# A change to a kernel

A Trainium2 kernel in raw Bass. Each change is traced through the code before it is run; then its result is given, and at the end why.

## The inputs

From the reference program:

~~~python
D_MODEL = 2048
BATCH = 1
SEQ = 512
DEPTH = 2
DEC_BATCH = 8
DEC_SEQ = 1
PAST_LEN = 2048
PAGE_SIZE = 128
HEAD_DIM = 128
H_A = D_MODEL // (2 * HEAD_DIM)
G_A = 2
R_A = H_A // G_A
CMP_BLOCK = 32
CMP_HID = 256
SEL_BLOCK = 64
N_SEL = 16
WINDOW = 512
H_B = D_MODEL // (2 * HEAD_DIM)
G_B = 2
R_B = H_B // G_B
H_IDX = 16
D_IDX = 128
TOPK_MAX = 256
D_CONV = D_MODEL
CONV_W = 3
N_BUCKETS = 32
REL_MAX_DIST = 1024
Q_BLOCK = 128
RMS_EPS = 1e-6
NEG = -1e30
SEL_FORCE = 1e4
N_ATT = (DEPTH + 1) // 2
N_CONV = DEPTH // 2
ATT_SPLIT = (H_A * HEAD_DIM,) + (G_A * HEAD_DIM,) * 6 + (3 * H_A, H_A * HEAD_DIM, H_B * HEAD_DIM, G_B * HEAD_DIM, G_B * HEAD_DIM, H_IDX * D_IDX, H_IDX, D_IDX, H_B * HEAD_DIM)
P_ATT = sum(ATT_SPLIT)
D_ATT_OUT = (H_A + H_B) * HEAD_DIM
kernel_name = 'hybrid_nsa_dsa_shortconv_decoder_step'
~~~

The reference program's inputs, by name, type and shape:

~~~text
x_prompt: float32 [1, 512, 2048]
x_sample: float32 [8, 1, 2048]
cache_nsa_cmp_k: float32 [1, 160, 128, 2, 128]
cache_nsa_cmp_v: float32 [1, 160, 128, 2, 128]
cache_nsa_slc_k: float32 [1, 160, 128, 2, 128]
cache_nsa_slc_v: float32 [1, 160, 128, 2, 128]
state_nsa_win_k: float32 [1, 8, 512, 2, 128]
state_nsa_win_v: float32 [1, 8, 512, 2, 128]
cache_dsa_k: float32 [1, 160, 128, 2, 128]
cache_dsa_v: float32 [1, 160, 128, 2, 128]
cache_dsa_idx_k: float32 [1, 160, 128, 128]
state_conv: float32 [1, 8, 2, 2048]
page_table: int32 [8, 16]
c_prompt: float32 [1, 2048]
c_sample: float32 [8, 2048]
w_ada: float32 [2, 2048, 6144]
b_ada: float32 [2, 6144]
norm_g: float32 [2, 2048]
rel_bias: float32 [32, 16]
w_in_att: float32 [1, 2048, 8360]
w_out_att: float32 [1, 2048, 2048]
cmp_pe_k: float32 [1, 32, 128]
cmp_w1_k: float32 [1, 4096, 256]
cmp_w2_k: float32 [1, 256, 128]
cmp_pe_v: float32 [1, 32, 128]
cmp_w1_v: float32 [1, 4096, 256]
cmp_w2_v: float32 [1, 256, 128]
w_in_conv: float32 [1, 2048, 8192]
conv_w: float32 [1, 3, 2048]
conv_b: float32 [1, 2048]
w_out_conv: float32 [1, 2048, 2048]
final_norm_g: float32 [2048]
~~~

## The kernel

This version passes the check below. Parts that the changes do not touch are left out, as marked.

~~~python
from contextlib import ExitStack, contextmanager
import concourse.bass as bass
from concourse import mybir
F32 = mybir.dt.float32
F32R = mybir.dt.float32r
I32 = mybir.dt.int32
ALU = mybir.AluOpType
ACT = mybir.ActivationFunctionType
AX = mybir.AxisListType.X
P = 128
D = 2048
KT = D // P
T = 512
TT = T // P
NS = 8
# ... lines 16 to 18 left out
G = 2
NH = 8
NI = 16
PAST = 2048
PG = 16
NPOOL = 160
WIN = 512
# ... lines 26 to 46 left out
class Kernel:
# ... lines 48 to 53 left out
    def sem(self, name):
        handle = self.nc.alloc_semaphore(name=f"{name}_{self.stages}")
        if self.stages:
            self.stage_sems.append(handle)
        return handle
# ... lines 59 to 75 left out
        return self.nc.dram_tensor(name, shape, F32, kind="Internal").ap()
def stage_load(k):
    nc, ps = k.nc, k.psum
    loaded, table_in = k.sem("ld_loaded"), k.sem("ld_table")
    turned, kept = k.sem("ld_turned"), k.sem("ld_kept")
# ... lines 81 to 161 left out
def stage_ada(k, layer):
    nc, ps = k.nc, k.psum
    rows_kept, turned, kept = (k.sem(f"ada_{n}") for n in ("rows_kept", "turned", "kept"))
    r = k.ring
    with ExitStack() as ctx:
        rows = k.sb(f"ada_rows{layer}", [C9, 2, 512], ctx=ctx)
        with nc.Block() as block:
# ... lines 169 to 199 left out
            def _(dve):
                with dve.Fori(0, 6) as j:
                    for c in range(2):
                        dve.wait_ge(turned, j * 2 + (c + 1))
                        dve.tensor_tensor(k.adaT[:, bass.ds(j * 8 + c * 4, 4), :], ps[:, 2 + c, 0:4 * C9].rearrange("p (f c) -> p f c", c=C9),
                                          k.vT[:, bass.ds(j * 8 + (layer * 48 + c * 4), 4)].unsqueeze(2).broadcast_to([P, 4, C9]), ALU.add).then_inc(kept, 1)
                dve.wait_ge(kept, 14)
    k.ring += 48
def stage_norm(k, layer):
    nc, ps = k.nc, k.psum
    sq_done, sum_mm, step, root, scaled, high, fin = (k.sem(f"nm_{n}") for n in ("square", "sum", "step", "root", "scaled", "high", "fin"))
    with ExitStack() as ctx:
# ... lines 212 to 217 left out
        hp = k.sb(f"nm_hp{layer}", [P, 4, T], ctx=ctx)
        with nc.Block() as block:
            @block.scalar
            def _(act):
                with act.Fori(0, KT // 2) as j:
                    for b in range(2):
                        act.wait_ge(sum_mm, j * 2 + (b + 1))
                        nc.scalar.activation(sq[:, b, :], k.xT[:, bass.ds(j * 2 + b, 1), :].rearrange("p o c -> p (o c)"), ACT.Square).then_inc(sq_done, 1)
# ... lines 226 to 229 left out
                for kt in range(KT):
                    act.wait_ge(scaled, kt + 1)
                    nc.scalar.activation(k.hh[:, kt, 0:T], hp[:, kt % 4, :], ACT.Identity, bias=k.adaT[:, kt, 0:1]).then_inc(high, 1)
# ... lines 233 to 243 left out
            def _(dve):
# ... lines 245 to 254 left out
                if layer < 2:
                    dve.scalar_tensor_tensor(out=ab[:, :, :], in0=k.adaT[:, KT:2 * KT, :], scalar=1.0,
                                             in1=k.vT[:, 96 + layer * KT:96 + (layer + 1) * KT].unsqueeze(2).broadcast_to([P, KT, C9]), op0=ALU.add, op1=ALU.mult)
                dve.wait_ge(root, 1)
                dve.wait_ge(step, then(dve.reciprocal(t[:, :], rs[:, :])))
                dve.wait_ge(step, then(dve.tensor_tensor(rs[:, :], t[:, :], t[:, :], ALU.mult)))
                dve.wait_ge(step, then(dve.tensor_tensor(rs[:, :], rs[:, :], v[:, :], ALU.mult)))
                dve.wait_ge(step, then(dve.tensor_scalar(rs[:, :], rs[:, :], -0.5, 1.5, ALU.mult, ALU.add)))
# ... lines 263 to 268 left out
                def scale(kt):
                    dve.scalar_tensor_tensor(out=hp[:, kt % 4, :], in0=k.xT[:, kt, 0:T], scalar=ab[:, kt, 0:1], in1=rs[:, 0:T], op0=ALU.mult, op1=ALU.mult).then_inc(scaled, 1)
                def low(kt):
                    dve.wait_ge(high, kt + 1)
                    dve.scalar_tensor_tensor(out=k.hl[:, kt, 0:T], in0=hp[:, kt % 4, :], scalar=k.adaT[:, kt, 0:1], in1=k.hh[:, kt, 0:T].bitcast(F32), op0=ALU.add, op1=ALU.subtract).then_inc(fin, 1)
# ... lines 274 to 282 left out
                dve.tensor_tensor(hs[:, :, :], hs[:, :, :], k.adaT[:, 0:KT, 1:C9], ALU.add).then_inc(scaled, 1)
                dve.wait_ge(high, KT + 1)
                dve.tensor_tensor(k.hl[:, :, T:TC], hs[:, :, :], k.hh[:, :, T:TC].bitcast(F32), ALU.subtract).then_inc(fin, 1)
                dve.wait_ge(fin, KT + 1)
class Split:
    def __init__(self, k):
        self.k, self.r = k, k.ring
        self.high, self.used = k.sem("sp_high"), k.sem("sp_used")
    def hi(self, act, s, j4):
        k, n = self.k, self.r + s
        act.wait_ge(k.w_in[n % 4], j4 * 4 + 16 * (n // 4 + 1))
        act.wait_ge(self.used, j4 + (s + 1))
        act.activation(k.wh[:, s % 2, :], k.w[:, n % 4, :], ACT.Copy).then_inc(self.high, 1)
    def lo(self, dve, s, j4):
# ... lines 297 to 307 stand in the diff
        mm.then_inc(self.used, 1)
def stage_project(k):
# ... lines 310 to 316 stand in the diff
    with ExitStack() as ctx:
        out = k.sb("pj_out", [P, 4, TC], ctx=ctx)
        with nc.Block() as block:
            @block.sync
            def _(sp):
                def load(n, slot, col):
                    sp.wait_ge(k.w_free, n + 1)
                    sp.dma_start(k.w[:, slot, :].rearrange("p (a n) -> p a n", n=P), k.i["w_in_att"][0, :, col].rearrange("(a p) n -> p a n", p=P)).then_inc(k.w_in[slot], 16)
                for first, col, count in RUNS:
                    with sp.Fori(0, count // 4) as j:
                        for s in range(4):
                            load(j * 4 + (r + first + s), (r + first + s) % 4, bass.ds(j * 512 + (col + s * P), P))
# ... lines 329 to 334 left out
                sp.dma_start(wg[:, :, WI_ROW:P], k.i["w_in_att"][0, :, WI_COL:WI_COL + NI].rearrange("(a p) n -> p a n", p=P)).then_inc(gate_w_in, 16)
            @block.tensor
            def _(pe):
                pe.sem_inc(kept_a, 4)
                pe.sem_inc(kept_v, 4)
                pe.sem_inc(sp_.used, 2)
                def tile(s, j4):
                    pe.wait_ge(kept_a, j4 + (s + 1))
                    pe.wait_ge(kept_v, j4 + (s + 1))
                    sp_.matmuls(pe, s, j4, (s % 4) * 2)
                with pe.Fori(0, rounds) as j:
                    for s in range(4):
                        tile(s, j * 4)
                for s in range(4 * rounds, NTILES):
                    tile(s, 0)
            @block.scalar
            def _(act):
                def step(s, j4, first=False, last=False):
                    if not last:
                        sp_.hi(act, s + 1, j4)
                    act.wait_ge(sp_.used, j4 + (s + 3))
# ... lines 356 to 361 stand in the diff
                with act.Fori(1, rounds) as j:
                    for s in range(4):
                        step(s, j * 4)
                for s in range(4 * rounds, NTILES):
# ... lines 366 to 371 stand in the diff
                    if not last:
                        sp_.lo(dve, s + 1, j4)
                    dve.wait_ge(sp_.used, j4 + (s + 3))
                    if not first:
                        dve.wait_ge(stored[s % 4], j4 * 4 + 16 * (s // 4))
                    dve.tensor_copy(out[:, s % 4, HC:TC], ps[:, (s % 4) * 2 + 1, 0:HC]).then_inc(kept_v, 1)
                sp_.lo(dve, 0, 0)
                for s in range(4):
                    step(s, 0, first=True)
                with dve.Fori(1, rounds) as j:
                    for s in range(4):
# ... lines 383 to 386 left out
            def _(pool):
                def store(s, j4, tile):
                    pool.wait_ge(kept_a, j4 + (s + 5))
                    pool.wait_ge(kept_v, j4 + (s + 5))
                    pool.dma_start(tile, out[:, s % 4, :]).then_inc(stored[s % 4], 16)
                with pool.Fori(0, rounds) as j:
                    for s in range(4):
                        store(s, j * 4, k.proj[bass.ds(j * 4 + s, 1)].rearrange("o p c -> (o p) c"))
                for s in range(4 * rounds, NTILES):
                    store(s, 0, k.proj[s])
                for s in range(4):
                    pool.wait_ge(stored[s], 16 * len(range(s, NTILES, 4)))
# ... lines 399 to 405 stand in the diff
        rows = k.sb("rw_rows", [P, 2, TT, 256], ctx=ctx)
        rows_s = k.sb("rw_rows_s", [NS, 2, 256], ctx=ctx)
        with nc.Block() as block:
            @block.sync
            def _(sp):
                for n, (tile, name) in enumerate(pairs + [(GW, None)]):
                    if n >= 2:
                        sp.wait_ge(turned, n - 1)
                    if name == "idx_k":
                        sp.dma_start(src[:, n % 2, 0, :], k.proj[tile]).then_inc(tile_in, 16)
                    elif name:
                        sp.dma_start(src[:, n % 2, :, :], k.proj[tile:tile + 2].rearrange("g p c -> p g c")).then_inc(tile_in, 16)
# ... lines 418 to 426 stand in the diff
                    pe.wait_ge(tile_in, 16 * (n + 1))
                    if n >= 2:
                        pe.wait_ge(rows_kept, 2 * (n - 1))
                    width, parts = P, 2 if name and name != "idx_k" else 1
                    for g in range(parts):
                        for i in range(TT):
                            at = i * 256 + g * P
                            pe.transpose(ps[:, 3 * (n % 2) + at // 512, at % 512:at % 512 + width], src[0:width, n % 2, g, i * P:(i + 1) * P], k.ident[0:width, 0:width])
                        mm = pe.transpose(ps[0:NS, 3 * (n % 2) + 2, g * P:g * P + width], src[0:width, n % 2, g, T:TC], k.ident[0:width, 0:width])
                    mm.then_inc(turned, 1)
            @block.vector
            def _(dve):
                for n, (tile, name) in enumerate(pairs + [(GW, None)]):
                    width = 256 if name and name != "idx_k" else P
                    dve.wait_ge(turned, n + 1)
                    if name:
                        if n >= 2:
                            dve.wait_ge(rows_out, 32 * (n - 1))
                        to, to_s = rows[:, n % 2, :, 0:width], rows_s[:, n % 2, 0:width]
                    b = 3 * (n % 2)
                    if not name:
                        for at, row, w in ((0, 0, NGA), (NGA, WI_ROW, NI)):
                            dve.tensor_copy(k.gw[:, :, at:at + w], ps[:, b:b + 2, :].rearrange("p b (i c) -> p (b i) c", c=256)[:, :, row:row + w])
                            dve.tensor_copy(k.gws[:, at:at + w], ps[0:NS, b + 2, row:row + w]).then_inc(rows_kept, 1)
                        continue
                    dve.tensor_copy(to, ps[:, b:b + 2, :].rearrange("p b (i c) -> p (b i) c", c=256)[:, :, 0:width]).then_inc(rows_kept, 1)
                    dve.tensor_copy(to_s, ps[0:NS, b + 2, 0:width]).then_inc(rows_kept, 1)
                dve.wait_ge(rows_kept, 2 * (len(pairs) + 1))
            @block.scalar
            def _(act):
                for n, (tile, name) in enumerate(pairs):
                    width = P if name == "idx_k" else 256
                    act.wait_ge(rows_kept, 2 * (n + 1))
                    flat = "a b (i p) g d -> p (a b i) (g d)" if width == 256 else "a b (i p) d -> p (a b i) d"
                    flat_s = "a b t g d -> (a b t) (g d)" if width == 256 else "a b t d -> (a b t) d"
                    act.dma_start(k.o[name + "_p"].rearrange(flat, p=P), rows[:, n % 2, :, 0:width]).then_inc(rows_out, 16)
                    out_s = k.o[name + "_s"]
                    if name[:3] == "win":
                        out_s = out_s[:, :, WIN - 1:WIN]
                    act.dma_start(out_s.rearrange(flat_s), rows_s[:, n % 2, 0:width]).then_inc(rows_out, 16)
                    act.wait_ge(rows_out, 32 * (n + 1))
def stage_sample_queries(k):
    nc = k.nc
    got, zero, step, out, back = (k.sem(f"sq_{n}") for n in ("got", "zero", "step", "out", "back"))
    with nc.Block() as block:
# ... lines 472 to 488 left out
        def _(dve):
            dve.wait_ge(k.s_sig, 2)
            dve.tensor_scalar(k.gw[:, :, 0:NGA], k.gw[:, :, 0:NGA], 1.0, None, ALU.add)
            dve.tensor_scalar(k.gws[:, 0:NGA], k.gws[:, 0:NGA], 1.0, None, ALU.add).then_inc(k.s_sig, 1)
            dve.wait_ge(k.s_sig, 3)
            dve.reciprocal(k.gw[:, :, 0:NGA], k.gw[:, :, 0:NGA])
            dve.reciprocal(k.gws[:, 0:NGA], k.gws[:, 0:NGA]).then_inc(step, 1)
# ... lines 496 to 505 left out
            dve.wait_ge(step, 2 + 2 * NH + NI)
            dve.wait_ge(back, 32)
            dve.tensor_scalar(k.wsel[:, :], k.const[:, C_BD16:C_BD16 + NS], k.wi_s[:, 0:1], None, ALU.mult).then_inc(step, 1)
            dve.wait_ge(step, 3 + 2 * NH + NI)
        @block.scalar
        def _(act):
            nc.scalar.activation(k.gw[:, :, 0:NGA], k.gw[:, :, 0:NGA], ACT.Exp, scale=-1.0).then_inc(k.s_sig, 1)
            nc.scalar.activation(k.gws[:, 0:NGA], k.gws[:, 0:NGA], ACT.Exp, scale=-1.0).then_inc(k.s_sig, 1)
def settle(k, eng):
    eng.sem_inc(k.settled[eng.engine], 1)
def off(i):
    return P * (i * (i + 1) // 2)
def stage_index_prompt(k):
    nc, ps = k.nc, k.psum
    q_in, mm_done, relu_done, added, step, chosen = [k.sem("ip_q_in0"), k.sem("ip_q_in1")], *(k.sem(f"ip_{n}") for n in ("mm", "relu", "added", "step", "chosen"))
# ... lines 521 to 573 left out
def load_pages(k, sp, cache, dst, arrived, s, first, count):
    _, pages = k.nc.values_load_multi_w_load_instructions(k.pages[0:1, bass.ds(s * PG + first, count)], engines=[sp.engine], min_val=0, max_val=NPOOL - 1,
                                                          skip_runtime_bounds_check_because="a page table holds numbers of pages of the pool only")
    for g, page in enumerate(pages):
        src = cache[0, bass.ds(page, 1)]
        src = src.rearrange("o p g d -> (o p) (g d)") if len(src.shape) == 4 else src.rearrange("o p d -> (o p) d")
        sp.dma_start(dst[:, g, :], src).then_inc(arrived, 16)
def stage_index_sample(k):
    nc, ps = k.nc, k.psum
    arrived = [k.sem("is_arrived0"), k.sem("is_arrived1")]
    turned, kept_a, kept_v, used, qcopy, relu_done, summed, scored, step = (k.sem(f"is_{n}") for n in
        ("turned", "kept_a", "kept_v", "used", "qcopy", "relu", "summed", "scored", "step"))
    with ExitStack() as ctx:
        pg = k.sb("is_pages", [P, 2, PG, P], ctx=ctx)
        kt = k.sb("is_keys", [P, 2, PAST], ctx=ctx)
        qs = k.sb("is_q", [P, 2, P], ctx=ctx)
# ... lines 590 to 653 left out
def stage_compress(k, which):
    nc, ps = k.nc, k.psum
    names = ("cz_w", "cz_prompt", "cz_zero", "cz_pe", "cz_pe_mm", "cz_pe_kept", "cz_turned", "cz_kept", "cz_picked", "cz_hid", "cz_x", "cz_exp",
             "cz_act", "cz_step", "cz_hid_turned", "cz_hid_kept", "cz_out", "cz_done", "cz_arrived0", "cz_arrived1")
    sems = [k.sem(n) for n in names]
    w_got, prompt_in, zeroed, pe_turned, pe_mm, pe_kept, turned, kept, picked, hid, x_done, exp_done, act_done, step, hid_turned, hid_kept, out_mm, done, arr0, arr1 = sems
    arrived = [arr0, arr1]
    keys = which == "k"
    dst = k.kcmp if keys else k.vcmp
    with ExitStack() as ctx:
# ... lines 664 to 668 left out
        pg = k.sb("cz_pg" + which, [P, 2, PG // 2, 256], ctx=ctx)
# ... lines 670 to 674 left out
        with nc.Block() as block:
# ... lines 676 to 739 left out
            def _(act):
                def copy(o, i):
                    return nc.scalar.activation(o, i, ACT.Copy)
# ... lines 743 to 746 left out
                def exp(j2, n):
# ... lines 748 to 818 left out
def stage_compressed_sample(k):
    nc, ps = k.nc, k.psum
    mm_done, step, exp_done, grouped, out_mm, ct_kept = (k.sem(f"cs_{n}") for n in ("mm", "step", "exp", "grouped", "out", "ct_kept"))
    R = NS * NH
    with ExitStack() as ctx:
        p = k.sb("cs_p", [R, 2, NCB], ctx=ctx)
        pt = k.sb("cs_pt", [P, R], ctx=ctx)
        st = k.sb("cs_stat", [R, 4], ctx=ctx)
        best = k.sb("cs_best", [NS * G, 8], ctx=ctx)
        with nc.Block() as block:
            @block.tensor
            def _(pe):
# ... lines 831 to 834 left out
                mm.then_inc(mm_done, 1)
                pe.wait_ge(step, 5)
                pe.matmul(ps[0:NS * G, 1, 0:NCB], k.const[0:R, C_R16:C_R16 + NS * G], p[:, 0, :], start=True, stop=True).then_inc(grouped, 1)
                pe.wait_ge(step, 8)
                pe.transpose(ps[:, 2, 0:R], p[:, :, :].rearrange("r a n -> r (a n)"), k.ident[0:R, 0:R]).then_inc(out_mm, 1)
# ... lines 840 to 844 left out
                mm.then_inc(out_mm, 1)
            @block.scalar
            def _(act):
                act.wait_ge(step, 3)
                nc.scalar.activation(p[:, 0, :], ps[0:R, 0, 0:NCB], ACT.Exp, bias=st[:, 1:2], accum_out=st[:, 2:3]).then_inc(exp_done, 1)
                act.wait_ge(out_mm, 1)
                nc.scalar.activation(pt[:, :], ps[:, 2, 0:R], ACT.Copy).then_inc(ct_kept, 1)
            @block.vector
            def _(dve):
                for m in range(2):
                    ins = dve.tensor_copy(k.tabs[:, m, :].rearrange("p (s h) -> p s h", h=NH), k.table[:, m * NH:(m + 1) * NH].unsqueeze(1).broadcast_to([32, NS, NH]))
                ins.then_inc(step, 1)
                dve.wait_ge(mm_done, 1)
                dve.reduce_max(st[:, 0:1], ps[0:R, 0, 0:NCB], AX).then_inc(step, 1)
                dve.wait_ge(step, 2)
                dve.tensor_scalar(st[:, 1:2], st[:, 0:1], -1.0, None, ALU.mult).then_inc(step, 1)
                dve.wait_ge(exp_done, 1)
                dve.reciprocal(st[:, 3:4], st[:, 2:3]).then_inc(step, 1)
                dve.wait_ge(step, 4)
                dve.tensor_scalar(p[:, 0, :], p[:, 0, :], st[:, 3:4], None, ALU.mult).then_inc(step, 1)
# ... lines 865 to 867 left out
                dve.tensor_reduce(k.msel[:, 0:NCB // 2], ps[0:NS * G, 1, 0:NCB].rearrange("p (n r) -> p n r", r=2), AX, ALU.add).then_inc(step, 1)
# ... lines 869 to 873 left out
                for c in (slice(0, 1), slice(31, 33)):
                    dve.tensor_scalar(k.msel[:, c], k.msel[:, c], 1e4, None, ALU.add).then_inc(step, 1)
# ... lines 876 to 884 left out
                dve.wait_ge(step, n)
                dve.tensor_scalar(k.msel[:, :], k.msel[:, :], TAKEN, NEG, ALU.not_equal, ALU.mult)
                dve.wait_ge(out_mm, 2)
                for g in range(G):
                    def cols(t):
                        return t.rearrange("p (s h) -> p s h", h=NH)[:, :, g * 4:(g + 1) * 4]
                    dve.tensor_copy(cols(k.oS[:, 0, :]), cols(ps[:, 3 + g, 0:R])).then_inc(step, 1)
                dve.wait_ge(step, n + 2)
def stage_attend_sample(k, kind):
    nc, ps = k.nc, k.psum
    mixer, npg, kname, vname, ktile, nkname, gate = {
# ... lines 896 to 905 stand in the diff
    hp = npg // 2
    tb = hp // 2
    kb = NK // 512
    hot0 = O_S + PAST - NK
    with ExitStack() as ctx:
        pg = k.sb("at_pg" + kind, [P, 2, hp, 256], ctx=ctx)
        kt = k.sb("at_kt" + kind, [P, 2, G, NK], ctx=ctx)
        qs = k.sb("at_q" + kind, [P, 2, G * R], ctx=ctx)
        p = k.sb("at_p" + kind, [R, NK + 1], ctx=ctx)
        pt = k.sb("at_pt" + kind, [P, npg, R], ctx=ctx)
        st = k.sb("at_st" + kind, [R, 8], ctx=ctx)
        pd = k.sb("at_pd" + kind, [R, NS], ctx=ctx)
        pn = k.sb("at_pn" + kind, [NS, R], ctx=ctx)
        vnew = k.sb("at_vn" + kind, [NS, 256], ctx=ctx)
# ... lines 920 to 925 stand in the diff
                if kind == "win":
# ... lines 927 to 946 stand in the diff
                pe.sem_inc(turned, 2 * tb)
                pe.sem_inc(used, 2)
                pe.sem_inc(kept_a, 1)
                pe.sem_inc(kept_v, 1)
                pe.sem_inc(vused, 2)
                pe.sem_inc(o_kept, 2)
                for c in range(kb + 1):
                    logits = ps[0:R, c, :] if c < kb else ps[0:R, 4, 0:1]
                    hot = k.hot[:, hot0 + c * 512:hot0 + (c + 1) * 512] if c < kb else k.hot[:, O_S + PAST:O_S + PAST + 1]
                    pe.matmul(logits, k.tabs[:, mixer, :], hot, start=True, stop=True)
                    if kind == "slc":
                        sel = k.msel[:, c * 8:(c + 1) * 8].unsqueeze(2).broadcast_to([NS * G, 8, 64]) if c < kb else k.msel[:, 32:33]
                        pe.matmul(logits, k.const[0:NS * G, C_RT:C_RT + R], sel, start=False, stop=True, skip_group_check=True)
                    if kind == "dsa":
                        sel = k.mask_s[:, c * 512:(c + 1) * 512] if c < kb else k.mask_s[:, PAST:PAST + 1]
# ... lines 962 to 986 stand in the diff
                pe.wait_ge(pt_kept_a, 2)
                pe.wait_ge(pt_kept_v, 1)
                pe.wait_ge(vnew_in, 16)
                with pe.Fori(0, NS // 2) as j:
                    for b in range(2):
                        pe.wait_ge(slot, j * 4 + (2 * b + 2))
                        pe.wait_ge(o_kept, j * 2 + (b + 1))
# ... lines 994 to 1002 stand in the diff
                    for s in range(NS):
                        mm = pe.transpose(ps[:, 2, (g * NS + s) * NH:(g * NS + s + 1) * NH], o[:, s, g * P:(g + 1) * P], k.ident[0:NH, 0:NH])
                mm.then_inc(o_turned, 1)
            def turned_keys(eng, copy, j, b, par, kept):
                for q in range(par, 2 * tb, 2):
                    eng.wait_ge(turned, j * (4 * tb) + (2 * tb * b + q + 2 * tb + 1))
                    copy(kt[:, b, :, q * 256:(q + 1) * 256], ps[:, 5 + par, :].rearrange("p (g q) -> p g q", g=G)).then_inc(kept, 1)
            @block.scalar
            def _(act):
                def copy(o, i):
                    return nc.scalar.activation(o, i, ACT.Copy)
                with act.Fori(0, NS // 2) as j:
                    for b in range(2):
# ... lines 1016 to 1033 stand in the diff
                    for b in range(2):
# ... lines 1035 to 1055 stand in the diff
                    dve.tensor_copy(pt[:, 8:16, :], ps[:, 6, :].rearrange("p (a r) -> p a r", r=R)).then_inc(pt_kept_v, 1)
                else:
                    dve.nop().then_inc(pt_kept_v, 1)
                with dve.Fori(0, NS // 2) as j:
                    for b in range(2):
                        dve.wait_ge(vused, j * 4 + (2 * b + 4))
                        dve.tensor_copy(o[:, bass.ds(j * 2 + b, 1), :].rearrange("p o c -> p (o c)"), ps[0:NH, b, 0:256]).then_inc(o_kept, 1)
                dve.wait_ge(o_turned, 1)
                for g in range(G):
                    def heads(t):
                        return t.rearrange("p (s h) -> p s h", h=NH)[:, :, g * 4:(g + 1) * 4]
                    own, to = heads(ps[:, 2, g * R:(g + 1) * R]), heads(k.oS[:, mixer, :])
                    if kind == "dsa":
                        dve.tensor_copy(to, own).then_inc(out_mm, 1)
                    else:
                        dve.tensor_tensor(to, own, to, ALU.add).then_inc(out_mm, 1)
                dve.wait_ge(out_mm, 2)
def stage_attend_prompt(k, mixer):
    nc, ps = k.nc, k.psum
# ... lines 1075 to 1077 left out
    HG = NH // G
# ... lines 1079 to 1081 left out
    SL = 2 if A else 4
    names = ("in0", "in1", "in2", "in3", "scaled", "qk", "added", "neg", "exp", "recip", "prob", "turned", "kept", "pv", "head", "fin", "ez", "zstep",
             "cqk", "cstep", "csub", "cexp", "cprob", "cturned", "ckept", "cmask", "vc", "zrecip")
    sems = [k.sem("pa_" + n) for n in names]
    in0, in1, in2, in3, scaled, qk, added, neg, exped, recip, prob, turned, kept, pv, head, fin, ez, zstep, cqk, cstep, csub, cexp, cprob, cturned, ckept, cmask_set, vc_out, zrecip = sems
    arrived = [in0, in1, in2, in3]
    loads = 8 if A else 5
    tile0, ztile, ytile = (QA, ZA, 0) if A else (QB, ZB, NH)
    tag = "AB"[mixer]
    ring = 4
    with ExitStack() as ctx:
# ... lines 1093 to 1100 left out
        pt = k.sb("pa_pt" + tag, [P, ring, T], ctx=ctx)
        st = k.sb("pa_st" + tag, [P, ring, 4], ctx=ctx)
# ... lines 1103 to 1107 left out
        with nc.Block() as block:
            @block.sync
            def _(sp):
# ... lines 1111 to 1114 left out
                with sp.Fori(0, G) as g:
                    for r in range(HG):
                        b = r % SL
                        sp.wait_ge(fin, g * HG + (r + 1))
                        def load(dst, src):
                            sp.dma_start(dst, src).then_inc(arrived[b], 16)
# ... lines 1121 to 1208 left out
            def _(dve):
                def logits(g, t):
# ... lines 1211 to 1216 left out
                    bias = ht[:, r % SL, T - n:T]
# ... lines 1218 to 1257 left out
                def compressed_probabilities(g, r):
# ... lines 1259 to 1262 left out
                    dve.tensor_reduce(cs[:, 1, :], lc[:, :, :], AX, ALU.add).then_inc(cstep, 1)
# ... lines 1264 to 1266 left out
                    dve.reciprocal(cs[:, 1, :], cs[:, 2, :]).then_inc(cstep, 1)
                    dve.wait_ge(cstep, at + 11)
                    dve.tensor_tensor(cs[:, 3, :], cs[:, 1, :], k.gw[:, :, bass.ds(g * (3 * HG) + 3 * r, 1)].rearrange("p i o -> p (i o)"), ALU.mult).then_inc(cstep, 1)
# ... lines 1270 to 1301 left out
                dve.wait_ge(fin, NH + SL)
            @block.gpsimd
            def _(pool):
# ... lines 1305 to 1308 left out
                def store(g, r):
                    pool.wait_ge(fin, g * HG + (r + 1 + SL))
                    pool.dma_start(k.y_rows[bass.ds(g * HG + (ytile + r), 1)].rearrange("o p c -> (o p) c"), yo[:, r % 2, :]).then_inc(k.y_out[r % 2], 16)
                with pool.Fori(0, G) as g:
                    for r in range(HG):
# ... lines 1314 to 1316 left out
                        pool.tensor_scalar(z, z, 1.0, None, ALU.add).then_inc(zstep, 1)
# ... lines 1318 to 1322 left out
                for b in range(2):
                    pool.wait_ge(k.y_out[b], 16 * (ytile + NH) // 2)
def stage_out(k, layer):
    nc, ps = k.nc, k.psum
    w_out = k.i["w_out_att" if layer == 0 else "w_out_conv"]
    freed, step, fin, y_high, y_low = (k.sem("ou_" + n) for n in ("freed", "step", "fin", "y_high", "y_low"))
    y_in = [k.sem(f"ou_y_in{b}") for b in range(4)]
    r = k.ring
    sp_ = Split(k)
    with ExitStack() as ctx:
        t = k.sb(f"ou_t{layer}", [P, 2, NS], ctx=ctx)
        y = k.sb(f"ou_y{layer}", [P, 4, TC], ctx=ctx)
        with nc.Block() as block:
            @block.sync
            def _(sp):
                for kt in range(KT):
                    if kt >= 4:
                        sp.wait_ge(y_low, kt - 3)
# ... lines 1341 to 1343 left out
                            sp.wait_ge(k.w_free, r + s + 1)
                            sp.dma_start(k.w[:, (r + s) % 4, :].rearrange("p (a n) -> p a n", n=P), w_out[0, :, s * P:(s + 1) * P].rearrange("(a p) n -> p a n", p=P)).then_inc(k.w_in[(r + s) % 4], 16)
                def load(s, j4, col):
                    sp.wait_ge(k.w_free, j4 + (r + s + 1))
                    sp.dma_start(k.w[:, (r + s) % 4, :].rearrange("p (a n) -> p a n", n=P), w_out[0, :, col].rearrange("(a p) n -> p a n", p=P)).then_inc(k.w_in[(r + s) % 4], 16)
                for s in range(2, 4):
                    load(s, 0, slice(s * P, (s + 1) * P))
                with sp.Fori(1, 4) as j:
                    for s in range(4):
                        load(s, j * 4, bass.ds(j * 512 + s * P, P))
            @block.tensor
# ... lines 1355 to 1365 stand in the diff
            def _(act):
                for kt in range(KT):
                    act.wait_ge(y_in[kt % 4], 16 * (kt // 4 + 1))
                    nc.scalar.activation(k.hh[:, kt, :], y[:, kt % 4, :], ACT.Copy).then_inc(y_high, 1)
                    if kt == KT - 2:
                        sp_.hi(act, 0, 0)
                with act.Fori(0, 3) as j:
                    for s in range(4):
                        sp_.hi(act, s + 1, j * 4)
                for s in range(12, 15):
                    sp_.hi(act, s + 1, 0)
            @block.vector
            def _(dve):
                for kt in range(KT):
                    dve.wait_ge(y_high, kt + 1)
                    dve.tensor_tensor(k.hl[:, kt, :], y[:, kt % 4, :], k.hh[:, kt, :].bitcast(F32), ALU.subtract).then_inc(y_low, 1)
                sp_.lo(dve, 0, 0)
                def tile(s, j4, last=False):
                    if not last:
                        sp_.lo(dve, s + 1, j4)
                    dve.wait_ge(sp_.used, j4 + (s + 3))
                    f = j4 + s
                    x = k.xT[:, bass.ds(f, 1), :].rearrange("p o c -> p (o c)")
                    ada = k.adaT[:, bass.ds(f + 2 * KT, 1), :].rearrange("p o c -> p (o c)")
                    b = 2 * (s % 4)
                    dve.tensor_tensor(t[:, s % 2, :], ps[:, b + 1, T - HC:HC], ada[:, 1:C9], ALU.mult).then_inc(step, 1)
                    dve.scalar_tensor_tensor(out=x[:, 0:HC], in0=ps[:, b, 0:HC], scalar=ada[:, 0:1], in1=x[:, 0:HC], op0=ALU.mult, op1=ALU.add)
                    dve.scalar_tensor_tensor(out=x[:, HC:T], in0=ps[:, b + 1, 0:T - HC], scalar=ada[:, 0:1], in1=x[:, HC:T], op0=ALU.mult, op1=ALU.add).then_inc(freed, 1)
                    dve.wait_ge(step, j4 + (s + 1))
                    dve.tensor_tensor(x[:, T:TC], t[:, s % 2, :], x[:, T:TC], ALU.add).then_inc(fin, 1)
# ... lines 1396 to 1403 left out
def stage_conv(k):
    nc, ps = k.nc, k.psum
    state_in, turned, st_kept, zeroed, cu_turned, cu_kept, out = (k.sem("cv_" + n) for n in ("state_in", "turned", "st_kept", "zeroed", "cu_turned", "cu_kept", "out"))
    freed = [k.sem(f"cv_freed{s}") for s in range(4)]
    step, ydone, zstep = k.sem("cv_step"), k.sem("cv_y"), k.sem("cv_zstep")
    zrecip = k.sem("cv_zrecip")
    r = k.ring
    sp_ = Split(k)
    CW = 96 + 48
    CBI = 96 + 96
    with ExitStack() as ctx:
# ... lines 1415 to 1425 left out
        with nc.Block() as block:
            @block.sync
            def _(sp):
                with sp.Fori(0, KT) as j:
                    for s in range(4):
                        sp.wait_ge(k.w_free, j * 4 + (r + s + 1))
                        sp.dma_start(k.w[:, (r + s) % 4, :].rearrange("p (a n) -> p a n", n=P), k.i["w_in_conv"][0, :, bass.ds(j * P + s * D, P)].rearrange("(a p) n -> p a n", p=P)).then_inc(k.w_in[(r + s) % 4], 16)
# ... lines 1433 to 1437 left out
            def _(pool):
                pool.memset(u[:, 0:2], 0.0).then_inc(zeroed, 1)
                pool.wait_ge(zeroed, 1)
                with pool.Fori(0, KT) as j:
                    pool.wait_ge(freed[3], j + 2)
                    settle(k, pool)
                    pool.tensor_scalar(e[:, :], e[:, :], 1.0, None, ALU.add).then_inc(zstep, 1)
# ... lines 1445 to 1447 left out
                    pool.dma_start(k.y_rows[bass.ds(j, 1)].rearrange("o p c -> (o p) c"), yo[:, :]).then_inc(k.y_out[0], 16)
                pool.wait_ge(k.y_out[0], 16 * (NH + KT))
            @block.tensor
            def _(pe):
                for s in range(4):
                    pe.sem_inc(freed[s], 1)
                pe.sem_inc(sp_.used, 2)
# ... lines 1455 to 1544 left out
def stage_final(k):
    nc, ps = k.nc, k.psum
    turned, kept_a, kept_v, out = (k.sem("fi_" + n) for n in ("turned", "kept_a", "kept_v", "out"))
# ... lines 1548 to 1586 left out
        k.ident = k.const[:, C_ID:C_ID + P]
# ... lines 1588 to 1716 left out
~~~

## The check

Each version is built for the chip and then run in the instruction-level simulator with its race detector on. The run must end, and the outputs must be finite and agree with the reference within bounds. A version can fail by a data race, a semaphore race, a deadlock, NaN or inf, wrong values, a read of memory that it has not written, or a refusal by the build. The simulator fills memory that was never written with NaN and refuses most reads of bytes that still belong to an earlier tile.

## Change 1, to the kernel above

~~~diff
--- before.py
+++ after.py
@@ -297,11 +297,13 @@
         k, n = self.k, self.r + s
         dve.wait_ge(self.high, j4 + (s + 1))
         dve.tensor_tensor(k.wl[:, s % 2, :], k.w[:, n % 4, :], k.wh[:, s % 2, :].bitcast(F32), ALU.subtract).then_inc(k.w_free, 1)
-    def matmuls(self, pe, s, j4, banks):
+    def matmuls(self, pe, s, j4, banks, ready=None):
         k, n = self.k, self.r + s
         pe.wait_ge(k.w_free, j4 + (n + 5))
         wh, wl = (t[:, s % 2, :].rearrange("p (a n) -> p a n", n=P) for t in (k.wh, k.wl))
         for kt in range(KT):
+            if ready:
+                pe.wait_ge(ready, kt + 1)
             for m, (w, x) in enumerate(((wh, k.hh), (wh, k.hl), (wl, k.hh))):
                 for hf in range(2):
                     mm = pe.matmul(k.psum[:, banks + hf, 0:HC], w[:, kt, :], x[:, kt, hf * HC:(hf + 1) * HC], start=(kt == 0 and m == 0), stop=(kt == KT - 1 and m == 2))
@@ -310,7 +312,7 @@
     nc, ps = k.nc, k.psum
     kept_a, kept_v = k.sem("pj_kept_a"), k.sem("pj_kept_v")
     stored = k.stored
-    gate_w_in = k.sem("pj_gate_w_in")
+    gate_w_in, moved = k.sem("pj_gate_w_in"), k.sem("pj_moved")
     r = k.ring
     sp_ = Split(k)
     rounds = NTILES // 4 - 1
@@ -356,6 +358,8 @@
                     if not first:
                         act.wait_ge(stored[s % 4], j4 * 4 + 16 * (s // 4))
                     nc.scalar.activation(out[:, s % 4, 0:HC], ps[:, (s % 4) * 2, 0:HC], ACT.Copy).then_inc(kept_a, 1)
+                for name in ("win_k", "win_v"):
+                    act.dma_start(k.o[name + "_s"][0, :, 0:WIN - 1], k.i["state_nsa_" + name][0, :, 1:WIN]).then_inc(moved, 16)
                 sp_.hi(act, 0, 0)
                 for s in range(4):
                     step(s, 0, first=True)
@@ -366,6 +370,7 @@
                     if s + 1 == NTILES - 1:
                         act.wait_ge(gate_w_in, 16)
                     step(s, 0, last=(s == NTILES - 1))
+                act.wait_ge(moved, 32)
             @block.vector
             def _(dve):
                 def step(s, j4, first=False, last=False):
@@ -399,7 +404,7 @@
     k.ring += NTILES
 def stage_rows(k):
     nc, ps = k.nc, k.psum
-    tile_in, turned, rows_kept, rows_out, moved = (k.sem(f"rw_{n}") for n in ("tile_in", "turned", "rows_kept", "rows_out", "moved"))
+    tile_in, turned, rows_kept, rows_out = (k.sem(f"rw_{n}") for n in ("tile_in", "turned", "rows_kept", "rows_out"))
     pairs = [(KC, "cmp_k"), (VC, "cmp_v"), (KS, "slc_k"), (VS, "slc_v"), (KW, "win_k"), (VW, "win_v"), (KB, "dsa_k"), (VB, "dsa_v"), (KI, "idx_k")]
     with ExitStack() as ctx:
         src = k.sb("rw_src", [P, 2, 2, TC], ctx=ctx)
@@ -418,9 +423,6 @@
                     else:
                         sp.dma_start(src[:, n % 2, 0, :], k.proj[tile]).then_inc(tile_in, 16)
                     sp.wait_ge(tile_in, 16 * (n + 1))
-                for name in ("win_k", "win_v"):
-                    sp.dma_start(k.o[name + "_s"][0, :, 0:WIN - 1], k.i["state_nsa_" + name][0, :, 1:WIN]).then_inc(moved, 16)
-                sp.wait_ge(moved, 32)
             @block.tensor
             def _(pe):
                 for n, (tile, name) in enumerate(pairs + [(GW, None)]):
@@ -896,10 +898,10 @@
         "slc": (0, PG, "cache_nsa_slc_k", "cache_nsa_slc_v", KS, "slc_v_s", 1),
         "win": (0, WIN // P, "state_nsa_win_k", "state_nsa_win_v", KW, "win_v_s", 2),
         "dsa": (1, PG, "cache_dsa_k", "cache_dsa_v", KB, "dsa_v_s", None)}[kind]
-    names = ("arr0", "arr1", "varr0", "varr1", "vnew", "turned", "kept_a", "kept_v", "used", "qcopy", "mm", "step", "exp", "pt", "pt_kept_a", "pt_kept_v", "slot", "vused", "o_kept", "o_turned", "out")
+    names = ("arr0", "arr1", "varr00", "varr01", "varr10", "varr11", "vnew", "turned", "kept_a", "kept_v", "used", "qcopy", "mm", "step", "exp", "pt", "pt_kept_a", "pt_kept_v", "slot", "vused", "o_kept", "o_turned", "out")
     sems = [k.sem("at_" + n) for n in names]
-    arr0, arr1, varr0, varr1, vnew_in, turned, kept_a, kept_v, used, qcopy, mm_done, step, exp_done, pt_mm, pt_kept_a, pt_kept_v, slot, vused, o_kept, o_turned, out_mm = sems
-    arrived, v_arrived = [arr0, arr1], [varr0, varr1]
+    arr0, arr1, varr00, varr01, varr10, varr11, vnew_in, turned, kept_a, kept_v, used, qcopy, mm_done, step, exp_done, pt_mm, pt_kept_a, pt_kept_v, slot, vused, o_kept, o_turned, out_mm = sems
+    arrived, v_arrived = [arr0, arr1], [[varr00, varr01], [varr10, varr11]]
     R = NS * NH
     qp = (k.qpa, k.qpb)[mixer]
     NK = npg * P
@@ -920,6 +922,12 @@
         pts = k.sb("at_pts" + kind, [P, 2, npg, NH], ctx=ctx)
         pns = k.sb("at_pns" + kind, [NS, 2, NH], ctx=ctx)
         o = k.sb("at_o" + kind, [NH, NS, 256], ctx=ctx)
+        values = [kt[:, b].rearrange("p g n -> p (g n)").rearrange("p (h a d) -> p h a d", h=2, d=256) for b in range(2)]
+        def load_half(eng, to, s, hf, name, sem):
+            if kind == "win":
+                eng.dma_start(to[:, hf, :, :], k.i[name][0, bass.ds(s, 1), hf * hp * P:(hf + 1) * hp * P].rearrange("o (n p) g d -> p (o n) (g d)", p=P)).then_inc(sem, 16)
+            else:
+                load_pages(k, eng, k.i[name], to[:, hf], sem, s, hf * hp, hp)
         with nc.Block() as block:
             @block.sync
             def _(sp):
@@ -927,20 +935,18 @@
                     sp.dma_start(vnew[:, :], k.o[nkname][0, :, WIN - 1].rearrange("s g d -> s (g d)")).then_inc(vnew_in, 16)
                 else:
                     sp.dma_start(vnew[:, :], k.o[nkname][0, :, 0].rearrange("s g d -> s (g d)")).then_inc(vnew_in, 16)
-                def half(s, hf, name, sem):
-                    if kind == "win":
-                        sp.dma_start(pg[:, hf, :, :], k.i[name][0, bass.ds(s, 1), hf * hp * P:(hf + 1) * hp * P].rearrange("o (n p) g d -> p (o n) (g d)", p=P)).then_inc(sem, 16)
-                        return
-                    load_pages(k, sp, k.i[name], pg[:, hf], sem, s, hf * hp, hp)
                 with sp.Fori(0, NS) as s:
                     for hf in range(2):
                         sp.wait_ge(turned, s * (2 * tb) + (hf * tb + tb))
-                        half(s, hf, kname, arrived[hf])
-                sp.wait_ge(turned, 2 * tb * (NS + 1))
-                with sp.Fori(0, NS) as s:
+                        load_half(sp, pg, s, hf, kname, arrived[hf])
+                for s in range(2):
+                    sp.wait_ge(used, NS + s + 1)
                     for hf in range(2):
-                        sp.wait_ge(vused, s * 2 + (hf + 1))
-                        half(s, hf, vname, v_arrived[hf])
+                        load_half(sp, values[s], s, hf, vname, v_arrived[s][hf])
+                with sp.Fori(1, NS // 2) as j:
+                    for b in range(2):
+                        sp.wait_ge(vused, j * 4 + 2 * b)
+                        load_half(sp, values[b], j * 2 + b, 0, vname, v_arrived[b][0])
             per = 16 * (1 if kind == "win" else hp)
             @block.tensor
             def _(pe):
@@ -962,25 +968,33 @@
                         pe.matmul(logits, k.const[0:NS, C_E8:C_E8 + R], sel, start=False, stop=True, skip_group_check=True)
                 for n in range(NS * G):
                     pe.matmul(ps[0:R, 4, 0:1], qp[:, n * R:(n + 1) * R], k.sT[:, ktile + n % G, n // G:n // G + 1], start=False, stop=True, skip_group_check=True)
-                with pe.Fori(0, NS // 2) as j:
-                    for b in range(2):
-                        for hf in range(2):
-                            pe.wait_ge(arrived[hf], j * (2 * per) + per * (b + 1))
-                            for c in range(tb):
-                                q = hf * tb + c
-                                pe.wait_ge(kept_v if q % 2 else kept_a, j * (2 * tb) + (tb * b + q // 2 + 1))
-                                for g in range(G):
-                                    for a in range(2):
-                                        mm = pe.transpose(ps[:, 5 + q % 2, g * 256 + a * P:g * 256 + (a + 1) * P], pg[:, hf, 2 * c + a, g * P:(g + 1) * P], k.ident)
-                                mm.then_inc(turned, 1)
-                        pe.wait_ge(qcopy, j * 2 + (b + 1))
-                        pe.wait_ge(kept_a, j * (2 * tb) + (tb * b + tb + 1))
-                        pe.wait_ge(kept_v, j * (2 * tb) + (tb * b + tb + 1))
-                        for c in range(kb):
+                def turn_keys(j2, s):
+                    for hf in range(2):
+                        pe.wait_ge(arrived[hf], j2 * per + per * (s + 1))
+                        for c in range(tb):
+                            q = hf * tb + c
+                            pe.wait_ge(kept_v if q % 2 else kept_a, j2 * tb + (tb * s + q // 2 + 1))
                             for g in range(G):
-                                mm = pe.matmul(ps[0:R, c, :], qs[:, b, g * R:(g + 1) * R], kt[:, b, g, c * 512:(c + 1) * 512], start=False, stop=True, skip_group_check=True)
-                        mm.then_inc(used, 1)
-                pe.wait_ge(step, kb + 6)
+                                for a in range(2):
+                                    mm = pe.transpose(ps[:, 5 + q % 2, g * 256 + a * P:g * 256 + (a + 1) * P], pg[:, hf, 2 * c + a, g * P:(g + 1) * P], k.ident)
+                            mm.then_inc(turned, 1)
+                def add_logits(j2, s):
+                    pe.wait_ge(qcopy, j2 + (s + 1))
+                    pe.wait_ge(kept_a, j2 * tb + (tb * s + tb + 1))
+                    pe.wait_ge(kept_v, j2 * tb + (tb * s + tb + 1))
+                    for c in range(kb):
+                        for g in range(G):
+                            mm = pe.matmul(ps[0:R, c, :], qs[:, s % 2, g * R:(g + 1) * R], kt[:, s % 2, g, c * 512:(c + 1) * 512], start=False, stop=True, skip_group_check=True)
+                    mm.then_inc(used, 1)
+                turn_keys(0, 0)
+                with pe.Fori(0, NS // 2 - 1) as j:
+                    for s in range(2):
+                        turn_keys(j * 2, s + 1)
+                        add_logits(j * 2, s)
+                turn_keys(0, NS - 1)
+                add_logits(0, NS - 2)
+                add_logits(0, NS - 1)
+                pe.wait_ge(step, 7)
                 for a in range(npg):
                     mm = pe.transpose(ps[:, 5 + a // 8, (a % 8) * R:(a % 8 + 1) * R], p[:, a * P:(a + 1) * P], k.ident[0:R, 0:R])
                 pe.transpose(ps[0:NS, 7, 0:R], pd[:, :], k.ident[0:R, 0:R]).then_inc(pt_mm, 1)
@@ -994,9 +1008,9 @@
                         settle(k, pe)
                         pe.matmul(ps[0:NH, b, 0:256], pns[:, b, :], vnew[:, :], start=True, stop=False)
                         for hf in range(2):
-                            pe.wait_ge(v_arrived[hf], j * (2 * per) + per * (b + 1))
+                            pe.wait_ge(v_arrived[b][hf], j * per + per)
                             for a in range(hp):
-                                mm = pe.matmul(ps[0:NH, b, 0:256], pts[:, b, hf * hp + a, :], pg[:, hf, a, :], start=False, stop=(hf == 1 and a == hp - 1))
+                                mm = pe.matmul(ps[0:NH, b, 0:256], pts[:, b, hf * hp + a, :], values[b][:, hf, a, :], start=False, stop=(hf == 1 and a == hp - 1))
                             mm.then_inc(vused, 1)
                 pe.wait_ge(o_kept, NS + 2)
                 for g in range(G):
@@ -1016,18 +1030,24 @@
                         act.wait_ge(used, j * 2 + (b + 1))
                         copy(qs[:, b, :], qp[:, bass.ds(j * (4 * R) + b * 2 * R, 2 * R)]).then_inc(qcopy, 1)
                         turned_keys(act, copy, j, b, 0, kept_a)
-                act.wait_ge(step, kb + 3)
-                nc.scalar.activation(p[:, :], p[:, :], ACT.Exp, bias=st[:, 6:7], accum_out=st[:, 7:8]).then_inc(exp_done, 1)
+                act.wait_ge(step, 3)
+                nc.scalar.activation(p[:, 0:NK].rearrange("r (b c) -> r b c", c=512), ps[0:R, 0:kb, :], ACT.Exp, bias=st[:, 6:7], accum_out=st[:, 7:8]).then_inc(exp_done, 1)
+                nc.scalar.activation(p[:, NK:NK + 1], ps[0:R, 4, 0:1], ACT.Exp, bias=st[:, 6:7]).then_inc(exp_done, 1)
                 act.wait_ge(pt_mm, 1)
                 copy(pt[:, 0:min(npg, 8), :], ps[:, 5, 0:min(npg, 8) * R].rearrange("p (a r) -> p a r", r=R)).then_inc(pt_kept_a, 1)
                 copy(pn[:, :], ps[0:NS, 7, 0:R]).then_inc(pt_kept_a, 1)
                 act.wait_ge(pt_kept_a, 2)
                 act.wait_ge(pt_kept_v, 1)
-                with act.Fori(0, NS // 2) as j:
+                def fill_slot(j2, s):
+                    act.wait_ge(vused, j2 * 2 + 2 * s)
+                    copy(pts[:, s % 2, :, :], pt[:, :, bass.ds(j2 * NH + s * NH, NH)]).then_inc(slot, 1)
+                    copy(pns[:, s % 2, :], pn[:, bass.ds(j2 * NH + s * NH, NH)]).then_inc(slot, 1)
+                for s in range(2):
+                    fill_slot(0, s)
+                with act.Fori(1, NS // 2) as j:
                     for b in range(2):
-                        act.wait_ge(vused, j * 4 + 2 * b)
-                        copy(pts[:, b, :, :], pt[:, :, bass.ds(j * (2 * NH) + b * NH, NH)]).then_inc(slot, 1)
-                        copy(pns[:, b, :], pn[:, bass.ds(j * (2 * NH) + b * NH, NH)]).then_inc(slot, 1)
+                        fill_slot(j * 2, b)
+                        load_half(act, values[b], j * 2 + b, 1, vname, v_arrived[b][1])
             @block.vector
             def _(dve):
                 with dve.Fori(0, NS // 2) as j:
@@ -1035,21 +1055,21 @@
                         dve.wait_ge(used, j * 2 + (b + 1))
                         turned_keys(dve, dve.tensor_copy, j, b, 1, kept_v)
                 dve.wait_ge(used, NS + 2)
-                for c in range(kb):
-                    dve.tensor_copy(p[:, c * 512:(c + 1) * 512], ps[0:R, c, :]).then_inc(step, 1)
-                dve.tensor_copy(p[:, NK:NK + 1], ps[0:R, 4, 0:1]).then_inc(step, 1)
-                dve.wait_ge(step, kb + 1)
-                dve.reduce_max(st[:, 5:6], p[:, :], AX).then_inc(step, 1)
-                dve.wait_ge(step, kb + 2)
-                dve.tensor_scalar(st[:, 6:7], st[:, 5:6], -1.0, None, ALU.mult).then_inc(step, 1)
-                dve.wait_ge(exp_done, 1)
-                dve.reciprocal(st[:, 4:5], st[:, 7:8]).then_inc(step, 1)
-                dve.wait_ge(step, kb + 4)
+                dve.tensor_reduce(st[:, 5:6], ps[0:R, 0:kb, :], mybir.AxisListType.XY, ALU.max).then_inc(step, 1)
+                dve.wait_ge(step, 1)
+                dve.tensor_tensor(st[:, 4:5], st[:, 5:6], ps[0:R, 4, 0:1], ALU.max).then_inc(step, 1)
+                dve.wait_ge(step, 2)
+                dve.tensor_scalar(st[:, 6:7], st[:, 4:5], -1.0, None, ALU.mult).then_inc(step, 1)
+                dve.wait_ge(exp_done, 2)
+                dve.tensor_tensor(st[:, 5:6], st[:, 7:8], p[:, NK:NK + 1], ALU.add).then_inc(step, 1)
+                dve.wait_ge(step, 4)
+                dve.reciprocal(st[:, 4:5], st[:, 5:6]).then_inc(step, 1)
+                dve.wait_ge(step, 5)
                 if gate is None:
                     dve.tensor_scalar(p[:, :], p[:, :], st[:, 4:5], None, ALU.mult).then_inc(step, 1)
                 else:
                     dve.tensor_scalar(p[:, :], p[:, :], st[:, 4:5], k.ga_s[:, gate:gate + 1], ALU.mult, ALU.mult).then_inc(step, 1)
-                dve.wait_ge(step, kb + 5)
+                dve.wait_ge(step, 6)
                 dve.tensor_scalar(pd[:, :], k.const[0:R, C_BD8:C_BD8 + NS], p[:, NK:NK + 1], None, ALU.mult).then_inc(step, 1)
                 dve.wait_ge(pt_mm, 1)
                 if npg > 8:
@@ -1355,11 +1375,13 @@
             def _(pe):
                 pe.sem_inc(freed, 4)
                 pe.sem_inc(sp_.used, 2)
-                pe.wait_ge(y_low, KT)
-                def tile(s, j4):
+                def tile(s, j4, ready=None):
                     pe.wait_ge(freed, j4 + (s + 1))
-                    sp_.matmuls(pe, s, j4, 2 * (s % 4))
-                with pe.Fori(0, 4) as j:
+                    sp_.matmuls(pe, s, j4, 2 * (s % 4), ready)
+                tile(0, 0, y_low)
+                for s in range(1, 4):
+                    tile(s, 0)
+                with pe.Fori(1, 4) as j:
                     for s in range(4):
                         tile(s, j * 4)
             @block.scalar
~~~

### Trace

1. The diff, in order.
 - `Split.matmuls` gains `ready`, a wait per `kt`.
 - `stage_project` allocates `moved`; ACT issues two DRAM copies and waits 32 at its end; `stage_rows` loses those copies, their semaphore and wait.
 - `stage_attend_sample`: `varr0/1` become four semaphores; `values` views `kt[:, b]`; `load_half` replaces `half`; SP loads values into `kt`, and ACT loads the second halves from j=1.
 - PE splits into `turn_keys` and `add_logits`, one sample apart, and waits `step` 7.
 - ACT takes exp straight from PSUM banks 0..kb-1 and 4; DVE reduces from those banks with renumbered `step`.
 - `fill_slot` handles `pts`/`pns`.
 - `stage_out`: the PE wait on `y_low` KT becomes per-`kt` waits in tile 0.

2. `stage_out`: can tile 0 read `hl[:, kt]` too early? `pe.wait_ge(ready, kt + 1)` counts `y_low`, incremented by the DVE subtract, which itself waited `y_high` kt+1, so `hh[:, kt]` is written too. Tiles 1 to 15 follow tile 0 on PE, after `y_low` 16. `w_free` n+5 for tile 0 comes from `lo(0)`, which DVE issues after all the `y_low` work, exactly as before. `Fori(1, 4)` gives j4 = 4, 8, 12: all 16 tiles are done. Closed.

3. The moved copies: rows 0 to WIN-2 of `win_k_s`, `win_v_s`. Two DMAs of 16 share `moved`, and the only wait is for 32, the full total. `stage_rows` writes row WIN-1 alone, in a later stage. Nothing else printed in `stage_project` touches `k.o`. ACT may issue DMAs (HWDGE). Nothing is lost with the removed wait, because `act.wait_ge(moved, 32)` stands in the stage that now issues them.

4. View shapes. For slc/dsa npg=16, hp=8, tb=4, NK=2048, kb=4: a `kt` slot is 2*2048=4096 = 2*8*256. For win npg=4, hp=2, tb=1, NK=512, kb=1: 1024 = 2*2*256. So `values[b]` is [P, 2, hp, 256], with h and a matching `pts` index `hf * hp + a`. The slot is contiguous along each partition, so the partition stays in dim 0.

5. Key pipeline on PE. Order: turn 0; then turn 1, add 0, turn 2, add 1, ... turn 6, add 5; turn 7, add 6, add 7. Does turning sample s+1 before adding s deadlock? `kept_a` starts at 1; turn(s+1), q=0 waits tb*(s+1)+1, all copies of s. Its q=1 waits for the same count of `kept_v`; its q from 2 on wait on copies of s+1, for which ACT and DVE wait `used` >= s+2. `used` starts at 2 and gains one per add; add(s-1) precedes turn(s+1), giving 2+s. With s=0: used 2, enough; with s=6: ACT needs 8, and adds 0..5 give 8. The `arrived` waits are per*(sample+1); SP loads sample s+1 once `turned` of s is reached. No cycle.

6. Slots in that pipeline: `kt[:, s%2]` and `qs[:, s%2]`, with j2 even, are the slots which ACT/DVE fill as b. `qcopy` needs sample+1. Sample s+1's copies go into the slot whose last reader is add(s-1), covered by `used`. Banks 5/6 are rewritten only after `kept`. Closed.

7. Can value loads overwrite live keys? SP waits `used` 9 for slot 0: 2 plus adds 0..6, and sample 6 is the last in slot 0. It waits 10 for slot 1, after sample 7. ACT/DVE writes precede through `kept` and those adds. Closed.

8. Value slots: `vused` starts at 2, two per sample, so it is 2s+4 after sample s. SP for sample s=2j+b waits 4j+2b=2s, meaning s-2 is finished; s=2 waits 4, after sample 0. s=7 waits 14, after sample 5. ACT's `fill_slot` waits the same 2s before its second-half load. Both halves are safe.

9. Semaphore mixing: `v_arrived[b][hf]` gains per = 128 (8 DMAs of 16), or 16 for win. PE waits (j+1)*per. The next increments of that semaphore need `vused`, which PE gives after its wait, so no wait is met early; the SP-then-ACT change of issuer on hf 1 is ordered by the same chain. The Trainium skill's DMA page warns of in-flight DMAs sharing a semaphore; here only the full total is waited.

10. Slot fills: `slot` rises by 2 per sample, PE waits 2(s+1). ACT fills 0 and 1 before anything, with vused 0 and 2 met by the initial 2. In the loop ACT waits on sample 0, whose values come from SP without ACT. No cycle. ACT reads `k.pages` through its own engine argument, `engines=[sp.engine]`; the table was already resident for the earlier loads.

11. Softmax. `step`: 1 max over banks 0..kb-1, 2 max with bank 4, 3 negate, 4 sum, 5 reciprocal, 6 scale, 7 pd. DVE waits 1, 2, `exp_done` 2, 4, 5, 6; PE waits 7, ACT 3. Is any bank read by two engines at once? DVE's reads end by step 2, ACT begins at step 3, and PE next writes banks 0 and 1 after 7. The PSUM page permits VectorE and ScalarE reads and allows one PSUM tensor input; step 2 has one.

12. `st` reuse: column 5 is rewritten at 4, its reader finished at 2; column 4 is rewritten at 5, its reader finished at 3. `accum_out` goes to column 7, main sum; the single extra column is added from `p[:, NK]`. Every byte of `p` is written by the two exps. The accumulator runs over a three-dimensional input; the ScalarE pages say it adds along the free dim, which here is all kb*512 values. Likewise XY reduces both free dims into [R, 1]. A builder objection to either form is not shown.

13. Later banks: `pt` transposes go to 5, 6 and 7 after step 7, and the last key copies were waited in add 7. DVE's `o` copy waits 2s+4, unchanged. No SBUF tile is added; only two semaphores are.

14. Weighing: the riskiest new access is the value DMA into `kt`, closed by `sp.wait_ge(used, NS + s + 1)` and `vused` 2s. Remaining doubt lies in the multi-dimensional accumulate and reduce, and in the extra page registers on SP and ACT. A pass is forecast.

Verdict before the run: it passes the check (chance of passing: 84 in 100).

### Result

The version passed the check.

## Why change 1 passed

A near version deadlocked:

~~~text
DeadlockException: Deadlock detected!
simulate(): machine quiescent with 18 timeline(s) still parked — deadlock:
  core 0 I-11798: parked on SemWait { wait: SyncWait { sync_type: semaphore, id: 209, ant_name: Some("sp_used_17"), wait_mode: sem_ge_imm, wait_value: Some(15), wait_reg: None }, receive_overhead_ns: 8 }
  core 0 I-12022: parked on SemWait { wait: SyncWait { sync_type: semaphore, id: 209, ant_name: Some("sp_used_17"), wait_mode: sem_ge_imm, wait_value: Some(15), wait_reg: None }, receive_overhead_ns: 7 }
[cut]
~~~

From that version to this one (the hunks that bear on the fault; 6 others are left out):

~~~diff
--- before.py
+++ after.py
@@ -1383,5 +1382,5 @@
                 for s in range(1, 4):
                     tile(s, 0)
-                with pe.Fori(1, 3) as j:
+                with pe.Fori(1, 4) as j:
                     for s in range(4):
                         tile(s, j * 4)
~~~

The trip count of the PE loop in `stage_out` could most easily have broken. The change takes tile 0 out of the loop for `ready`, runs tiles 1 to 3 in Python, and leaves the rest to `with pe.Fori(1, 4) as j:`, so j4 is 4, 8, 12 and sixteen tiles run. `pe.sem_inc(sp_.used, 2)` plus one increment per tile brings `used` to 18, the value that the last `j4 + (s + 3)` wait needs.

The near version has `pe.Fori(1, 3)`: twelve tiles, and `used` stops at 14. DVE's wait for tile 12 is 12 + 3 = 15. In `hi`, ACT waits `s + 1`: 14 for s = 13 is met, 15 for s = 14 is not. The message shows two parked waits on `sp_used_17` for 15, likely this pair; it does not name the engines. The deciding rule comes from the code: PE must supply every increment that its consumers count.

The value loads into `kt` are kept safe by `sp.wait_ge(used, NS + s + 1)`, 9 and 10: 2 plus seven or eight `add_logits`. Slot reuse is kept safe by the `vused` wait of 2s, which is reached when sample s-2 is done. Weakening either of these waits was not run.

On a chip. No chip run of this version is shown, and a pass in the simulator leaves that open.

The trace in hindsight. The forecast was right. Step 2 decided it: "`Fori(1, 4)` gives j4 = 4, 8, 12: all 16 tiles are done" is the count that the near version lacks. Steps 5, 7 and 8 close the key pipeline and the reuse of `kt` for values, and their counts hold on recount. Step 10's "the table was already resident" rests on lines left out. Step 12 left a doubt over builder objections to accumulating over a three-dimensional input and to the `XY` reduce; the pass settles that the build and simulator accept them. It likewise settles step 14's doubt over page registers on SP and ACT, for the build.

To carry over. When a change peels first trips out of a loop on a producing engine, add the peeled and looped trips and compare the semaphore's final value with the largest wait on each consuming engine.
